# A change to a kernel

A Trainium2 kernel in raw Bass. Each change is traced through the code before it is run; then its result is given, and at the end why.

## The inputs

From the reference program:

~~~python
D_MODEL = 1024
BATCH = 1
SEQ = 256
DEPTH = 1
MEM_LEN = 256
EPS = 1e-6
HG_HEADS = 4
HG_FDIM = 128
HG_IDIM = 128
HG_WIDTH = HG_HEADS * HG_IDIM
GLA_HEADS = 4
GLA_KDIM = 64
GLA_VDIM = 128
GLA_WIDTH = GLA_HEADS * GLA_VDIM
GLA_GATE_RANK = 16
GLA_GATE_NORMALIZER = 16.0
MIX_WIDTH = HG_WIDTH + GLA_WIDTH
CHUNK = 64
IN_SPLITS = (HG_HEADS * HG_FDIM,
             HG_HEADS * HG_FDIM,
             HG_WIDTH,
             HG_WIDTH,
             GLA_HEADS * GLA_KDIM,
             GLA_HEADS * GLA_KDIM,
             GLA_WIDTH,
             GLA_WIDTH,
             GLA_GATE_RANK)
IN_WIDTH = sum(IN_SPLITS)
XA_HEADS = 4
XA_HDIM = D_MODEL // XA_HEADS
N_EXPERTS = 32
TOP_K = 4
D_EXPERT = D_MODEL
SWIGLU_LIMIT = 7.0
SWIGLU_ALPHA = 1.702
MOE_BLOCK = 256
kernel_name = "hybrid_hgrn2_gla_xattn_moe"
_drawn_inputs = setup_inputs
def setup_inputs(seed: int = 0) -> dict:
    key = jax.random.key(seed)
    ks = jax.random.split(key, 24)
    f32 = jnp.float32
    nrm = lambda k, shape, scale: jax.random.normal(k, shape, f32) * scale
    gain = lambda k, shape: 1.0 + 0.05 * jax.random.normal(k, shape, f32)
    L, D, E, F = DEPTH, D_MODEL, N_EXPERTS, D_EXPERT
    return {
        "x": nrm(ks[0], (BATCH, SEQ, D), 1.0),
        "mem": nrm(ks[1], (BATCH, MEM_LEN, D), 1.0),
        "norm_mix_w": gain(ks[2], (L, D)),
        "w_in": nrm(ks[3], (L, D, IN_WIDTH), D ** -0.5),
        "hg_lb_logits": nrm(ks[4], (L + 1, HG_HEADS * HG_FDIM), 0.1),
        "hg_onorm_w": gain(ks[5], (L, HG_IDIM)),
        "gla_w_gk2": nrm(ks[6], (L, GLA_GATE_RANK, GLA_HEADS * GLA_KDIM), GLA_GATE_RANK ** -0.5),
        "gla_b_gk": nrm(ks[7], (L, GLA_HEADS * GLA_KDIM), 0.1),
        "gla_onorm_w": gain(ks[8], (L, GLA_VDIM)),
        "w_out": nrm(ks[9], (L, MIX_WIDTH, D), MIX_WIDTH ** -0.5),
        "norm_xa_w": gain(ks[10], (L, D)),
        "norm_mem_w": gain(ks[11], (L, D)),
        "w_xq": nrm(ks[12], (L, D, D), D ** -0.5),
        "w_xkv": nrm(ks[13], (L, D, 2 * D), D ** -0.5),
        "w_xo": nrm(ks[14], (L, D, D), D ** -0.5),
        "norm_moe_w": gain(ks[15], (L, D)),
        "w_router": nrm(ks[16], (L, D, E), D ** -0.5),
        "b_router": nrm(ks[17], (L, E), 0.01),
        "w_gate_up": nrm(ks[18], (L, E, D, 2 * F), D ** -0.5),
        "b_gate_up": nrm(ks[19], (L, E, 2 * F), 0.01),
        "w_down": nrm(ks[20], (L, E, F, D), F ** -0.5),
        "b_down": nrm(ks[21], (L, E, D), 0.01),
        "norm_final_w": gain(ks[22], (D,)),
    }
def setup_inputs(seed=0):
    import zlib
    import numpy as np
    out = dict(_drawn_inputs(seed))
    spreads = {}
    factors = {'hg_lb_logits': 3.645,
     'norm_xa_w': 8.0,
     'b_gate_up': 8.0,
     'b_down': 8.0,
     'b_router': 3.085}
    for name, (base, spread) in spreads.items():
        noise = np.random.default_rng([zlib.crc32(name.encode()), seed]).standard_normal(out[name].shape)
        drawn = base * np.exp(spread * noise) if base else spread * noise
        out[name] = __import__('jax').numpy.asarray(drawn.astype(out[name].dtype))
    for name, factor in factors.items():
        out[name] = (out[name] * factor).astype(out[name].dtype)
    return out
~~~

## The kernel

This version passes the check below. Parts that the changes do not touch are left out, as marked.

~~~python
from contextlib import ExitStack
import numpy as np
import concourse.bass as bass
from concourse import mybir
F32 = mybir.dt.float32
BF16 = mybir.dt.bfloat16
I32 = mybir.dt.int32
U32 = mybir.dt.uint32
ALU = mybir.AluOpType
ACT = mybir.ActivationFunctionType
AX = mybir.AxisListType
P = 128
D = 1024
T = 256
NT = T // P
KT = D // P
EPS = 1e-6
CHUNK = 64
VD = 128
HEADS = 4
QT = 6
GKD = 64
# ... lines 23 to 26 left out
E = 32
TOPK = 4
LIMIT = 7.0
ALPHA = 1.702
ROWS = 64
MAXB = T // ROWS
CHUNKS = 12
# ... lines 34 to 40 stand in the diff
          ("w_xkv", 3 * PW, "xv11"), ("w_xq", 0, "xq1"), ("w_xq", PW, "xq3"), ("w_xo", 0, "xo01"), ("w_xo", PW, "xo11")]
LEVELS = [1, 2, 4, 8, 16, 32, 64, 128]
def four(name):
    return [f"{name}{t}{h}" for t in range(2) for h in range(2)]
def level_jobs(s):
    return [f"lv{s}_h{t}" for t in range(NT if s < P else 1)] + [f"lv{s}_g{half}" for half in range(2)]
JOBS = (four("xT") + ["hf0", "hf1", "glr", "z"] + four("mT") + ["hq0", "hq1", "fT0", "fT1", "b0", "b1", "b2", "gq", "gk"]
        + ["hi0", "hi1"] + level_jobs(1) + ["gv0", "gv1"] + level_jobs(2) + ["hg0", "hg1"] + level_jobs(4)
        + ["gg0", "gg1"] + level_jobs(8) + ["xk0", "xk1"] + level_jobs(16) + ["xk2"] + level_jobs(32)
# ... lines 50 to 60 stand in the diff
def build(nc, A, out):
    ctx = ExitStack()
    with ctx:
        ctx.enter_context(nc.allow_non_contiguous_dma("small vectors are laid out by feature"))
        def sb(name, cols, dt=F32, rows=P):
            return ctx.enter_context(nc.sbuf_tensor(name, [rows, cols], dt))
        sem = {n: ctx.enter_context(nc.semaphore(n)) for n in SEMS}
# ... lines 68 to 71 left out
        early_in = [ctx.enter_context(nc.semaphore(f"early_in{k}")) for k in range(EARLY)]
        chunk_in = [ctx.enter_context(nc.semaphore(f"chunk_in{k}")) for k in range(CHUNKS)]
        banks = [ctx.enter_context(nc.psum_tensor(f"bank{b}", [P, 512], F32)) for b in range(8)]
        ring = sb("ring", CHUNKS * 2048)
# ... lines 76 to 94 stand in the diff
        stat = sb("stat", 96)
        idx8 = sb("idx8", NT * 8, U32)
        table = sb("table", 3 * E + 1, I32, rows=1)
        def fm(t, off=0):
            return t[:, off:off + KT * T].rearrange("p (k t) -> p k t", t=T)
        def tm(t, off=0, n=D):
            return t[:, off:off + NT * n].rearrange("p (t n) -> p t n", n=n)
        x_res = tm(x_res_t)
        hT, yT, aT, oT = fm(region1), fm(region1), fm(region1), fm(region1)
        memT, h2T = fm(region2), fm(region2)
        f_tok = tm(region3, 0, 512)
# ... lines 106 to 112 stand in the diff
        squares = region6[:, 1024:2048]
        gates = tm(region6)
        rest = tm(region6)
        probsT = region6[:, :].rearrange("p (h m t) -> p h m t", h=XH, m=2)
        qT = region7[:, 0:1536].rearrange("p (k t) -> p k t", t=T)
        kT = region7[:, 1536:3072].rearrange("p (k t) -> p k t", t=T)
        bT = region7[:, 3072:4608].rearrange("p (k t) -> p k t", t=T)
        w_glr = region7[:, 3072:3200].rearrange("p (k n) -> p k n", n=RANK)
# ... lines 121 to 127 stand in the diff
        act_t, g_t, u_t, sg_t, yb = (region7[:, c:c + 512] for c in range(1664, 4224, 512))
        w_router = region7[:, 1024:1280].rearrange("p (k n) -> p k n", n=E)
        b_router = region7[:, 1280:1280 + E]
        xn, h2 = tm(region10), tm(region10)
        R = r_t[:, :].rearrange("p (a k t) -> p a k t", a=2, t=T)
        qxT = fm(r_t)
        h2_parts = r_t[:, :].bitcast(BF16).rearrange("p (i t n) -> p i t n", i=3, t=NT)
        o_tok = r_t[:, 0:NT * D].rearrange("p (t n) -> p t n", n=D)
        S = s_t[:, :].rearrange("p (h a i) -> p h a i", h=2 * HEADS, a=3)
        def S_gla(half):
            return S[:, HEADS + half::2, :, :]
        g_tok = tm(s_t, 0, 768)
        sig_f = tm(s_t, 1536, 512)
        l_z = tm(s_t, 2560, 256)
        xv0, xv1 = tm(tmp_t, 0, 512), tm(s_t, 0, 512)
        tmp = tmp_t[:, :].rearrange("p (a n) -> p a n", a=2)
# ... lines 144 to 151 stand in the diff
        rstd = stat[:, 0:8]
        ssq = stat[:, 8:16]
        hsq = stat[:, 16:32].rearrange("p (t h) -> p t h", t=NT)
        hrms = stat[:, 64:80].rearrange("p (t h) -> p t h", t=NT)
        newton = stat[:, 80:96].rearrange("p (a n) -> p a n", a=2)
# ... lines 157 to 164 stand in the diff
        def panel(n):
            s = n % SLOTS
            return ring[:, s * 4096:(s + 1) * 4096].rearrange("p (k n) -> p k n", n=PW)
        def chunk(k):
            return ring[:, k * 2048:(k + 1) * 2048]
        def bank_of(job):
            return banks[JOBS.index(job) % 8]
        def wait_full(eng, job):
            n = JOBS.index(job)
            eng.wait_ge(bank_full[n % 8], n // 8 + 1)
# ... lines 175 to 177 left out
        def taken(ins, job):
            ins.then_inc(bank_taken[JOBS.index(job) % 8], 1)
# ... lines 180 to 185 left out
        def _(sp):
            for t in range(NT):
                sp.dma_start(x_res[:, t, :], A["x"][0, t * P:(t + 1) * P, :]).then_inc(x_in[t], 16)
            sp.dma_start(w_mix, by_feature(A["norm_mix_w"][0])).then_inc(sem["w_mix_in"], 16)
            weight = {"w_in": A["w_in"], "w_xkv": A["w_xkv"], "w_out": A["w_out"], "w_xq": A["w_xq"], "w_xo": A["w_xo"]}
            for n, (name, c0, _) in enumerate(PANELS):
                if n >= SLOTS:
                    wait_full(sp, PANELS[n - SLOTS][2])
                src = weight[name][0, :, c0:c0 + PW].rearrange("(k p) n -> p k n", p=P)
                sp.dma_start(panel(n), src).then_inc(panel_in[n % SLOTS], 16)
                if n == 0:
                    sp.dma_start(lb2, A["hg_lb_logits"].rearrange("(o a) n -> o a n", o=1).broadcast_to([P, 2, 512])).then_inc(sem["lb_in"], 16)
                    sp.dma_start(w_glr, A["w_in"][0, :, C_GLR:C_GLR + RANK].rearrange("(k p) n -> p k n", p=P)).then_inc(sem["glr_in"], 16)
                    sp.dma_start(gk2, A["gla_w_gk2"][0]).then_inc(sem["glr_in"], 16)
                    sp.dma_start(gk_bias, A["gla_b_gk"].broadcast_to([P, 256])).then_inc(sem["gk_bias_in"], 16)
                    sp.dma_start(mem_raw, A["mem"][0].rearrange("(t p) n -> p t n", p=P)).then_inc(sem["mem_in"], 16)
            def load_chunk(e, k, dst=None, signal=None):
                dst = chunk(k) if dst is None else dst
                if k < GU_CHUNKS:
                    src = A["w_gate_up"][0, e, k * P:(k + 1) * P, :]
                else:
                    j = k - GU_CHUNKS
                    src = A["w_down"][0, e, 2 * j * P:(2 * j + 2) * P, :].rearrange("(a p) n -> p a n", p=P)
                    dst = dst.rearrange("p (a n) -> p a n", a=2)
                sp.dma_start(dst, src).then_inc(chunk_in[k] if signal is None else signal, 16)
# ... lines 211 to 217 stand in the diff
                if job in slots:
# ... lines 219 to 230 stand in the diff
            used = used_before(1)
            for k in range(CHUNKS):
                sp.wait_ge(sem["chunk_used"], used + (k + 1))
                load_chunk(2 if k < EARLY else 1, k)
            with sp.Fori(2, E - 1) as e:
                used = used_before(e)
                for k in range(EARLY, CHUNKS):
                    sp.wait_ge(sem["chunk_used"], used + (k + 1))
                    load_chunk(e, k)
                used = used_before(e + 1)
                for k in range(EARLY):
                    sp.wait_ge(sem["chunk_used"], used + (k + 1))
                    load_chunk(e + 1, k)
            used = used_before(E - 1)
# ... lines 245 to 254 stand in the diff
            def link(ins):
                steps[0] += 1
                ins.then_inc(sem["pool_step"], 1)
                pool.wait_ge(sem["pool_step"], steps[0])
            link(pool.memset(ident[:, :], 0.0))
            link(pool.affine_select(out=ident[:, :], in_=ident[:, :], compare_op=ALU.not_equal, fill=1.0, base=0,
                                    pattern=[[-1, P]], channel_multiplier=1))
            link(pool.memset(ones[:, :], 1.0))
            link(pool.affine_select(out=tri[:, :], in_=ones[:, :], compare_op=ALU.is_ge, fill=0.0, base=0,
                                    pattern=[[1, P]], channel_multiplier=-1))
# ... lines 265 to 270 stand in the diff
            pool.dma_start(w_moe, by_feature(A["norm_moe_w"][0])).then_inc(sem["vec_in"], 16)
            pool.dma_start(w_xa, by_feature(A["norm_xa_w"][0])).then_inc(sem["vec_in"], 16)
            pool.dma_start(onorm[:, 0:VD], A["hg_onorm_w"].broadcast_to([P, VD])).then_inc(sem["vec_in"], 16)
            pool.dma_start(onorm[:, VD:2 * VD], A["gla_onorm_w"].broadcast_to([P, VD])).then_inc(sem["vec_in"], 16)
            for n, s in enumerate(LEVELS[:-1]):
                m = masks[:, n, :].rearrange("p (b a r) -> p b a r", a=2, r=s)
                link(pool.memset(masks[:, n, :], 0.0))
                link(pool.memset(m[:, :, 1, :], 1.0))
                link(pool.affine_select(out=m[:, :, 1, :], in_=m[:, :, 1, :], compare_op=ALU.is_ge, fill=0.0, base=0,
                                        pattern=[[-2 * s, P // (2 * s)], [0, s]], channel_multiplier=1))
                pool.affine_select(out=m[:, :, 1, :], in_=m[:, :, 1, :], compare_op=ALU.is_gt, fill=0.0, base=s,
                                   pattern=[[2 * s, P // (2 * s)], [0, s]], channel_multiplier=-1).then_inc(sem["masks_ready"], 1)
            for job in ("b0", "b1", "b2"):
                wait_full(pool, job)
            pool.memset(s_t[:, :], 0.0).then_inc(sem["s_zeroed"], 1)
            wait_full(pool, "diag")
            pool.dma_start(w_router, A["w_router"][0].rearrange("(k p) n -> p k n", p=P)).then_inc(sem["router_in"], 16)
            pool.dma_start(b_router, A["b_router"].broadcast_to([P, E])).then_inc(sem["router_in"], 16)
            for job in level_jobs(64):
                wait_taken(pool, job)
            pool.dma_start(norm_row, A["norm_moe_w"].broadcast_to([P, D])).then_inc(sem["moe_row_in"], 16)
            pool.memset(yb, 0.0).then_inc(sem["yb_ready"], 1)
# ... lines 293 to 308 stand in the diff
            def begin(job):
                n = done[0]
                assert JOBS[n] == job, (JOBS[n], job)
                if n >= 8:
                    wait_taken(pe, JOBS[n - 8])
                return banks[n % 8]
            def end(ins):
                ins.then_inc(bank_full[done[0] % 8], 1)
                done[0] += 1
# ... lines 318 to 344 left out
            def level(n):
# ... lines 346 to 355 left out
                for half in range(2):
                    bk = begin(f"lv{s}_g{half}")
                    for h in range(2):
                        rows = R[GKD * half:GKD * (half + 1), n % 2, HEADS + h, :]
# ... lines 360 to 364 left out
            normed_transposes("xT", x_res, x_diag, sem["x_diag"])
# ... lines 366 to 370 left out
            pe.wait_ge(sem["glr_in"], 32)
# ... lines 372 to 459 left out
            normed_transposes("aT", x_res, x1_diag, sem["x1_diag"])
# ... lines 461 to 478 left out
            for h in range(XH):
                pe.wait_ge(sem["p_ready"], 2 * (h // 2) + 2)
# ... lines 481 to 501 left out
            pe.wait_ge(sem["router_in"], 32)
            for t in range(NT):
                pe.wait_ge(sem["x2_diag"], t + 1)
                transposes("eT", t, x_res, x2_diag[:, t, :])
                for h in range(2):
                    wait_taken(pe, f"eT{t}{h}")
                bk = begin(f"router{t}")
# ... lines 509 to 516 stand in the diff
                for half in range(2):
                    pe.matmul(bank_y[t][half][:, :], zeros[:, 0:P], zeros, start=True, stop=False, skip_group_check=True)
            pe.wait_ge(sem["chosen_ready"], NT)
            bk = begin("rank")
            pe.matmul(bk[:, 0:E], strict[:, :], chosen[:, 0, :], start=True, stop=True)
            pe.matmul(bk[:, E:2 * E], ones[:, :], chosen[:, 0, :], start=True, stop=False)
            end(pe.matmul(bk[:, E:2 * E], strict[:, :], chosen[:, 1, :], start=False, stop=True))
# ... lines 524 to 554 stand in the diff
                with pe.Fori(0, blocks) as c:
                    w1 = pe.snap(first + c + 1)
                    pe.wait_ge(sem["sel_ready"], w1)
                    for k in range(KT):
                        for i in range(3):
                            for t in range(NT):
                                last = pe.matmul(bank_a[:, k * ROWS:(k + 1) * ROWS], h2_parts[:, i, t, k * P:(k + 1) * P],
                                                 sel[:, t, :], start=(i == 0 and t == 0), stop=(i == 2 and t == NT - 1),
# ... lines 563 to 569 stand in the diff
                        wk = places[k]
                        last = pair(bank_g, xbT[:, k, :], wk[:, 0:D], False, k == KT - 1)
                        if k == KT - 1:
                            last.then_inc(sem["gate_done"], 1)
                        pair(bank_u, xbT[:, k, :], wk[:, D:2 * D], False, k == KT - 1).then_inc(sem["chunk_used"], 1)
                    pe.wait_ge(sem["yb_ready"], w1)
                    scatter()
# ... lines 577 to 588 left out
                    for j in range(CHUNKS - GU_CHUNKS):
                        pe.wait_ge(*arrivals[GU_CHUNKS + j])
                        for a in range(2):
                            f = 2 * j + a
                            last = pair(bank_d, actT[:, f, :], places[GU_CHUNKS + j][:, a * D:(a + 1) * D], f == 0, f == KT - 1)
                        last.then_inc(sem["chunk_used"], 1)
            ring_places = [chunk(k) for k in range(CHUNKS)]
            expert(0, ring_places, [(chunk_in[k], 16) for k in range(CHUNKS)])
            expert(1, [early[k][:, 0:2 * D] for k in range(EARLY)] + ring_places[EARLY:],
                   [(early_in[k], 16) for k in range(EARLY)] + [(chunk_in[k], 32) for k in range(EARLY, CHUNKS)])
            with pe.Fori(2, E) as e:
                n_early, n_late = pe.snap(16 * e), pe.snap(16 * e + 16)
# ... lines 601 to 607 stand in the diff
                return nc.scalar.activation(out_, in_, func, **kw)
            def rows_squared(src, i, t, signal):
                fn(squares, src[:, t, :], ACT.Square, accum_out=ssq[:, i + t:i + t + 1]).then_inc(signal, 1)
                act.wait_ge(signal, t + 1)
            def take(job, dst, src=None, **kw):
                wait_full(act, job)
                src = bank_of(job)[:, :] if src is None else src
                taken(fn(dst, src, ACT.Copy, **kw), job)
            def tiles(job, n):
                return bank_of(job)[:, :].rearrange("p (k t) -> p k t", t=n)
            for t in range(NT):
                act.wait_ge(x_in[t], 16)
                rows_squared(x_res, 0, t, sem["x_squared"])
            act.wait_ge(sem["mem_in"], 16)
            for t in range(NT):
                rows_squared(mem_raw, 2, t, sem["mem_squared"])
            act.wait_ge(sem["lb_diff"], 1)
            fn(lb2[:, 0, :], lb2[:, 0, :], ACT.Sigmoid).then_inc(sem["lb_sigmoid"], 1)
# ... lines 626 to 630 left out
            fn(ez, ez, ACT.Exp).then_inc(sem["z_exp"], 1)
            act.wait_ge(sem["z_exp"], 1)
            fn(l_z, ez, ACT.Ln, bias=1.0).then_inc(sem["z_ln"], 1)
            for t in range(NT):
                act.wait_ge(sem["f_ready"], t + 1)
                fn(g_tok[:, t, 0:512], f_tok[:, t, :], ACT.Ln).then_inc(sem["lnf_ready"], 1)
            for i in range(2):
                wait_full(act, f"hq{i}")
                fn(tmp[:, i, :], bank_of(f"hq{i}")[:, :], ACT.Sigmoid).then_inc(sem["hq_sigmoid"], 1)
# ... lines 640 to 643 left out
            def decay(n):
                act.wait_ge(sem["r_diff"], n + 1)
                fn(R[:, n % 2], R[:, n % 2], ACT.Exp).then_inc(sem["r_exp"], 1)
            def gate_sigmoid(name, i):
                for t in range(NT):
# ... lines 649 to 653 left out
                    fn(tmp[:, t, :], bank_of(f"{name}{t}")[:, :], ACT.Sigmoid).then_inc(sem["gate_sigmoid"], 1)
# ... lines 655 to 682 left out
            for t in range(NT):
                for h in range(2):
                    wait_taken(act, f"out{h}{t}")
                rows_squared(x_res, 4, t, sem["x1_squared"])
# ... lines 687 to 689 left out
            for h in range(2):
                for t in range(NT):
                    job = f"sc{t}{h}"
                    act.wait_ge(sem["neg_max"], 2 * h + t + 1)
                    for i in range(2):
                        a = 2 * h + i
                        ins = fn(probs[:, t, a, :], bank_of(job)[:, i * T:(i + 1) * T], ACT.Exp,
# ... lines 697 to 703 left out
            for t in range(NT):
                for h in range(2):
                    wait_taken(act, f"xo{h}{t}")
                rows_squared(x_res, 6, t, sem["x2_squared"])
            def cut(i, t):
                if i == 0:
                    act.wait_ge(sem["h2_ready"], t + 1)
                else:
                    act.wait_ge(sem["rest_ready"], (i - 1) * NT + t + 1)
                fn(h2_parts[:, i, t], (h2 if i == 0 else rest)[:, t, :], ACT.Copy).then_inc(sem["part_ready"], 1)
            def gate_exps(t):
                act.wait_ge(sem["gate_max"], t + 1)
                fn(gate_ex[:, t, :], logits[:, t, :], ACT.Exp, bias=ngmax[:, t:t + 1]).then_inc(sem["gate_exps"], 1)
# ... lines 717 to 725 left out
            wait_taken(act, "table")
            with act.Fori(0, E) as e:
                blocks = act.value_load(table[0:1, bass.ds(e, 1)], min_val=1, max_val=MAXB)
                first = act.value_load(table[0:1, bass.ds(e + E, 1)], min_val=0, max_val=MAXB * E)
                with act.Fori(0, blocks) as c:
                    w1 = act.snap(first + c + 1)
                    act.wait_ge(sem["xb_psum"], w1)
                    fn(xbT, bank_a[:, :].rearrange("p (k r) -> p k r", r=ROWS), ACT.Copy).then_inc(sem["xb_ready"], 1)
                    act.wait_ge(sem["g_clamped"], w1)
                    fn(sg_t, g_t, ACT.Sigmoid, scale=ALPHA).then_inc(sem["sig_ready"], 1)
                    act.wait_ge(sem["comb_psum"], w1)
                    fn(combT, bank_d[:, 0:T], ACT.Copy).then_inc(sem["comb_ready"], 1)
                    act.wait_ge(sem["actT_psum"], w1)
                    fn(actT.rearrange("p (h i) r -> p i h r", h=2), bank_a[:, :].rearrange("p (i h r) -> p i h r", h=2, r=ROWS),
                       ACT.Copy).then_inc(sem["actT_ready"], 1)
# ... lines 741 to 748 stand in the diff
            steps = [0]
            def link(ins):
                steps[0] += 1
                ins.then_inc(sem["dve_step"], 1)
                dve.wait_ge(sem["dve_step"], steps[0])
            def tiles(job, n):
                return bank_of(job)[:, :].rearrange("p (k t) -> p k t", t=n)
            def inv_rms(dst, src, n):
                w = src.shape[1]
                a, t = newton[:, 0, 0:w], newton[:, 1, 0:w]
                link(v.tensor_scalar(src, src, 1.0 / n, EPS, ALU.mult, ALU.add))
                v.tensor_scalar(a, src, -0.5, None, ALU.mult)
                link(v.tensor_scalar(dst.bitcast(I32), src.bitcast(I32), 1, None, ALU.arith_shift_right))
                link(v.tensor_scalar(dst.bitcast(I32), dst.bitcast(I32), -1.0, float(0x5F3759DF), ALU.mult, ALU.add))
                for _ in range(3):
                    if w == 1:
                        link(v.scalar_tensor_tensor(t, dst, dst, a, ALU.mult, ALU.mult))
                    else:
                        link(v.tensor_tensor(t, dst, dst, ALU.mult))
                        link(v.tensor_tensor(t, t, a, ALU.mult))
                    link(v.scalar_tensor_tensor(dst, t, 1.5, dst, ALU.add, ALU.mult))
            def norm_diag(t, i, squared, diag, signal):
                dve.wait_ge(squared, t + 1)
                inv_rms(rstd[:, i + t:i + t + 1], ssq[:, i + t:i + t + 1], D)
                v.tensor_scalar(diag[:, t, :], ident[:, :], rstd[:, i + t:i + t + 1], None, ALU.mult).then_inc(signal, 1)
# ... lines 774 to 785 left out
            dve.wait_ge(sem["w_mix_in"], 16)
            weigh("xT", hT, w_mix)
            dve.wait_ge(sem["lb_in"], 16)
            v.tensor_tensor(lb2[:, 0, :], lb2[:, 0, :], lb2[:, 1, :], ALU.subtract).then_inc(sem["lb_diff"], 1)
# ... lines 790 to 793 left out
            for t in range(NT):
                wait_taken(dve, f"hf{t}")
                link(v.tensor_tensor(f_tok[:, t, :], lb2[:, 1, :], sig_f[:, t, :], ALU.mult))
                v.tensor_tensor(f_tok[:, t, :], f_tok[:, t, :], lb2[:, 0, :], ALU.add).then_inc(sem["f_ready"], 1)
            dve.wait_ge(sem["gk_bias_in"], 16)
            wait_full(dve, "z")
            ins = v.tensor_tensor(zb, tiles("z", 256), gk_bias.unsqueeze(1).broadcast_to([P, NT, 256]), ALU.add)
            taken(ins, "z")
            wait_taken(dve, "z")
            v.scalar_tensor_tensor(ez, zb, -1.0, zb, ALU.mult, ALU.min).then_inc(sem["z_abs"], 1)
            dve.wait_ge(sem["vec_in"], 80)
            weigh("mT", memT, w_mem)
            dve.wait_ge(sem["z_ln"], 1)
            v.scalar_tensor_tensor(g_tok[:, :, 512:768], zb, 0.0, l_z, ALU.min, ALU.subtract).then_inc(sem["g_ready"], 1)
# ... lines 808 to 819 left out
            def differences(n):
# ... lines 821 to 825 left out
                if s < CHUNK:
# ... lines 827 to 830 left out
                    v.tensor_tensor(r2, b2, last, ALU.subtract).then_inc(sem["r_diff"], 1)
# ... lines 832 to 836 left out
                if s == CHUNK:
                    for c in (0, 2):
                        v.tensor_tensor(r[:, :, c, :], end_of(c), b[:, :, c, :], ALU.subtract)
                        ins = v.tensor_copy(r[:, :, c + 1, :], b[:, :, c + 1, :])
                else:
# ... lines 842 to 845 left out
                    ins = v.tensor_tensor(r[:, :, 0, :], r[:, :, 0, :], end_of(1), ALU.add)
                ins.then_inc(sem["r_diff"], 1)
            def decayed(n):
# ... lines 849 to 854 left out
                v.tensor_tensor(r2, r2, q2, ALU.mult).then_inc(sem["r_ready"], 1)
# ... lines 856 to 868 left out
            def gate(name, g):
                for t in range(NT):
# ... lines 871 to 876 left out
                    v.tensor_tensor(d4, d4, onorm[:, g * VD:(g + 1) * VD].unsqueeze(1).broadcast_to([P, HEADS, VD]),
                                    ALU.mult).then_inc(sem["gate_ready"], 1)
# ... lines 879 to 895 left out
            v.tensor_tensor(R[:, 0], qT, kT, ALU.mult).then_inc(sem["r_ready"], 1)
            wait_taken(dve, "diag")
            for t in range(NT):
                for g, group in enumerate("hg"):
                    job = f"o{t}{group}"
                    wait_full(dve, job)
                    for h in range(HEADS):
                        hh = g * HEADS + h
                        ins = v.scalar_tensor_tensor(o_tok[:, t, hh * VD:(hh + 1) * VD], v_tok[:, t, hh * VD:(hh + 1) * VD],
# ... lines 905 to 913 left out
                v.tensor_tensor(ot, ot, gates[:, t, :], ALU.mult).then_inc(sem["y_ready"], 1)
# ... lines 915 to 924 left out
            for h in range(2):
                for t in range(NT):
                    wait_full(dve, f"sc{t}{h}")
                    v.tensor_reduce(nmax[:, t, 2 * h:2 * h + 2], tiles(f"sc{t}{h}", T), AX.X, ALU.max,
                                    negate=True).then_inc(sem["neg_max"], 1)
            for h in range(2):
                for t in range(NT):
# ... lines 932 to 935 left out
                    v.tensor_tensor(p2, p2, r.unsqueeze(2).broadcast_to([P, 2, T]), ALU.mult).then_inc(sem["p_ready"], 1)
            def experts_input(t):
                v.scalar_tensor_tensor(h2[:, t, :], x_res[:, t, :], rstd[:, 6 + t:7 + t], norm_row, ALU.mult,
                                       ALU.mult).then_inc(sem["h2_ready"], 1)
            def choose(t):
# ... lines 941 to 944 left out
                v.tensor_scalar(ngmax[:, t:t + 1], top8[:, t, 0:1], -1.0, None, ALU.mult).then_inc(sem["gate_max"], 1)
                link(v.max_index(idx8[:, t * 8:(t + 1) * 8], top8[:, t, :], logits[:, t, :]))
                link(v.tensor_copy(idxf[:, t, :], idx8[:, t * 8:(t + 1) * 8]))
                for r in range(TOPK):
                    if r == 0:
                        link(v.tensor_scalar(chosen[:, t, :], iota[:, 0:E], idxf[:, t, r:r + 1], None, ALU.is_equal))
                    else:
                        ins = v.scalar_tensor_tensor(chosen[:, t, :], iota[:, 0:E], idxf[:, t, r:r + 1], chosen[:, t, :],
# ... lines 953 to 955 left out
                ins.then_inc(sem["chosen_ready"], 1)
            add_rows("xo", 0)
            norm_diag(0, 6, sem["x2_squared"], x2_diag, sem["x2_diag"])
            dve.wait_ge(sem["moe_row_in"], 16)
# ... lines 960 to 962 left out
            norm_diag(1, 6, sem["x2_squared"], x2_diag, sem["x2_diag"])
            experts_input(1)
            weigh_tile("eT", 1, h2T, w_moe)
            v.memset(selg[:, :, :], 0.0)
# ... lines 967 to 972 stand in the diff
            for m in range(2, MAXB):
                ins = v.scalar_tensor_tensor(nb_col, count, float(m * ROWS), nb_col, ALU.is_gt, ALU.add)
                if m < MAXB - 1:
                    link(ins)
            taken(ins, "count")
            wait_full(dve, "rank")
            ins = v.scalar_tensor_tensor(rank_m, bank_of("rank")[:, 0:NT * E].rearrange("p (t e) -> p t e", e=E), 1.0, chosen,
                                         ALU.add, ALU.mult)
            taken(ins, "rank")
# ... lines 982 to 1007 stand in the diff
                    dve.wait_ge(sem["gate_done"], w1)
                    v.tensor_scalar(g_t, bank_g[:, :], LIMIT, None, ALU.min).then_inc(sem["g_clamped"], 1)
                    dve.wait_ge(sem["chunk_used"], dve.snap(CHUNKS * w1 - (CHUNKS - GU_CHUNKS)))
                    v.tensor_scalar(u_t, bank_u[:, :], LIMIT, -LIMIT, ALU.min, ALU.max).then_inc(sem["u_clamped"], 1)
                    for t in range(NT):
                        for half in range(2):
                            ins = v.tensor_scalar(selg[:, t, half * ROWS:(half + 1) * ROWS], rows, rank_m[:, t, bass.ds(e, 1)],
                                                  gate_tok[:, t, bass.ds(e, 1)], ALU.is_equal, ALU.mult)
                    ins.then_inc(sem["selg_ready"], 1)
                    dve.wait_ge(sem["u_clamped"], w1)
                    v.scalar_tensor_tensor(u_t, u_t, 1.0, g_t, ALU.add, ALU.mult).then_inc(sem["up_gated"], 1)
# ... lines 1019 to 1035 stand in the diff
def kernel(**inputs):
    import concourse.bacc as bacc
    from concourse.bass_utils import run_bass_kernel_spmd
# ... lines 1039 to 1048 left out
~~~

## The check

Each version is built for the chip and then run in the instruction-level simulator with its race detector on. The run must end, and the outputs must be finite and agree with the reference within bounds. A version can fail by a data race, a semaphore race, a deadlock, NaN or inf, wrong values, a read of memory that it has not written, or a refusal by the build. The simulator fills memory that was never written with NaN and refuses most reads of bytes that still belong to an earlier tile.

## Change 1, to the kernel above

~~~diff
--- before.py
+++ after.py
@@ -34,7 +34,7 @@
 GU_CHUNKS = KT
 PW = 512
 SLOTS = 6
-EARLY = 6
+EARLY = 8
 PANELS = [("w_in", C_HF, "hf1"), ("w_in", C_HQ, "hq1"), ("w_in", C_GQ, "gk"), ("w_in", C_HI, "hi1"),
           ("w_in", C_GV, "gv1"), ("w_in", C_HG, "hg1"), ("w_in", C_GG, "gg1"), ("w_xkv", 0, "xk1"),
           ("w_xkv", PW, "xk3"), ("w_xkv", 2 * PW, "xv01"), ("w_out", 0, "out01"), ("w_out", PW, "out11"),
@@ -50,11 +50,11 @@
         + level_jobs(64) + ["xv00", "xv01"] + level_jobs(128) + ["diag", "o0h", "o0g", "o1h", "o1g", "xv10"]
         + ["yT00", "yT01", "out00", "yT10", "yT11", "out10", "out01", "out11", "xk3"] + four("aT") + ["xq0", "xq1", "xq2", "xq3"]
         + ["sc00", "sc10", "sc01", "sc11", "xv11", "pT0", "pT1", "pT2", "pT3", "pv0", "pv1", "pv2", "pv3"]
-        + ["xo00", "xo10", "xo01", "xo11", "eT00", "eT01", "router0", "eT10", "eT11", "router1", "rank", "count", "table", "gT"])
-SEMS = """w_mix_in mem_in vec_in lb_in glr_in gk_bias_in router_in moe_row_in final_row_in bias_in
+        + ["xo00", "xo10", "xo01", "xo11", "eT00", "eT01", "router0", "eT10", "eT11", "router1", "rank", "count", "gT", "table"])
+SEMS = """w_mix_in mem_in vec_in lb_in glr_in gk_bias_in router_in moe_row_in final_row_in down_bias_in gu_bias_in
  consts_ready masks_ready s_zeroed x_squared x_diag mem_squared mem_diag lb_diff lb_sigmoid f_ready lnf_ready
  z_abs z_exp z_ln g_ready hq_sigmoid r_diff r_exp r_ready gate_sigmoid gate_ready y_ready x1_squared x1_diag
- neg_max p_ready x2_squared x2_diag h2_ready gate_max gate_exps chosen_ready gates_ready up_gated part_ready rest_ready
+ neg_max p_ready x2_squared x2_diag gu_bias_ready h2_ready gate_max gate_exps chosen_ready gates_ready up_gated part_ready rest_ready
  dve_step pool_step sel_ready xb_psum xb_ready comb_psum comb_ready gate_done
  g_clamped u_clamped sig_ready act_ready selg_ready chunk_used actT_psum actT_ready yb_ready
  scattered out_summed out_squared out_ready stored""".split()
@@ -76,19 +76,20 @@
         x_res_t = sb("x_res", NT * D)
         region1 = sb("region1", KT * T)
         region2 = sb("region2", KT * T)
-        region3 = sb("region3", KT * T)
+        region3_tmp = sb("region3_tmp", KT * T + 1024)
+        region3, tmp_t = region3_tmp[:, 0:KT * T], region3_tmp[:, KT * T:]
         region5 = sb("region5", NT * D)
         region6 = sb("region6", NT * D)
         region7 = sb("region7", 3 * QT * T)
         region10 = sb("region10", NT * D)
         r_t = sb("r_levels", 2 * QT * T)
-        s_t = sb("s_matrices", 2 * HEADS * 3 * P)
-        tmp_t = sb("tmp", 1024)
-        row_t = sb("rows", 1024)
+        s_rows = sb("s_rows", 2 * HEADS * 3 * P + 1024)
+        s_t, row_t = s_rows[:, 0:2 * HEADS * 3 * P], s_rows[:, 2 * HEADS * 3 * P:]
         ident = sb("ident", P)
         tri = sb("tri", P)
         strict = sb("strict", P)
         ones = sb("ones", P)
+        ident3 = sb("ident3", E)
         iota = sb("iota", T)
         onorm = sb("onorm", 2 * VD)
         cols = sb("norm_cols", 4 * KT)
@@ -106,7 +107,8 @@
         zb = tm(region3, 1024, 256)
         ez = tm(region3, 1536, 256)
         xkT = fm(region3)
-        b_gu = region3[:, 0:2 * D]
+        b_gu = region3[:, 0:D].bitcast(BF16)
+        b_gu_raw = region3_tmp[:, D:3 * D]
         mem_raw, v_tok = tm(region5), tm(region5)
         probs = region5[:, :].rearrange("p (t h m) -> p t h m", t=NT, h=XH)
         lb2 = region6[:, 0:1024].rearrange("p (a n) -> p a n", a=2)
@@ -121,7 +123,7 @@
         gk2 = region7[0:RANK, 3200:3456]
         glrT = region7[0:RANK, 3456:3712]
         sel = region7[:, 0:NT * ROWS // 2].bitcast(BF16).rearrange("p (t r) -> p t r", t=NT)
-        one_hot = region7[:, 64:64 + ROWS]
+        one_hot = region7[:, 64:64 + ROWS // 2].bitcast(BF16)
         selg = region7[:, 128:384].rearrange("p (t r) -> p t r", t=NT)
         combT = region7[:, 384:640]
         xbT, actT = (region7[:, c:c + KT * ROWS].rearrange("p (k r) -> p k r", r=ROWS) for c in (640, 1152))
@@ -144,8 +146,9 @@
         gk_bias = tmp_t[:, 0:256]
         x_diag, mem_diag = tm(tmp_t, 512, P), tm(tmp_t, 768, P)
         x1_diag, x2_diag = tm(s_t, 2048, P), tm(s_t, 2304, P)
-        small = tmp_t
-        early = [region5, s_t, region1, region2, region10, region6]
+        small = region7[:, 1664:2176]
+        early = [region5[:, :], s_rows[:, 0:2 * D], region1[:, :], b_gu_raw, s_rows[:, 2 * D:4 * D],
+                 region2[:, :], region10[:, :], region6[:, :]]
         masks = row_t[:, 0:(len(LEVELS) - 1) * P].rearrange("p (l i) -> p l i", i=P)
         norm_row = row_t[:, :]
         w_mix, w_xa, w_mem, w_moe = (cols[:, i * KT:(i + 1) * KT] for i in range(4))
@@ -157,8 +160,8 @@
         dots = stat[:, 32:48].rearrange("p (t h) -> p t h", t=NT)
         nmax = stat[:, 48:56].rearrange("p (t h) -> p t h", t=NT)
         psums = stat[:, 56:64].rearrange("p (t h) -> p t h", t=NT)
-        logits, chosen, gate_ex, gate_tok, rank_m = (small[:, c:c + NT * E].rearrange("p (t e) -> p t e", t=NT)
-                                                     for c in range(0, 320, 64))
+        logits, chosen, gate_ex = (small[:, c:c + NT * E].rearrange("p (t e) -> p t e", t=NT) for c in range(0, 192, 64))
+        gate_tok, rank_m = (region7[:, c:c + NT * E].rearrange("p (t e) -> p t e", t=NT) for c in (4224, 4288))
         top8, idxf = (small[:, c:c + NT * 8].rearrange("p (t e) -> p t e", t=NT) for c in (320, 336))
         gsum, ngmax, nb_col = small[:, 352:354], small[:, 354:356], small[0:E, 356:357]
         table_f = small[0:1, 360:360 + 3 * E]
@@ -211,7 +214,7 @@
             def load_early(k):
                 load_chunk(1, k, early[k][:, 0:2 * D], early_in[k])
             slots = {PANELS[n][2]: n % SLOTS for n in range(len(PANELS) - SLOTS, len(PANELS))}
-            places = {"pT3": [0], "pv3": [1], "xo11": [2], "router1": [3]}
+            places = {"pT3": [0], "pv3": [1], "xo11": [2, 3], "eT11": [4], "router1": [5]}
             for job in JOBS:
                 if job in slots or job in places:
                     wait_full(sp, job)
@@ -219,12 +222,16 @@
                     load_chunk(0, 2 * slots[job])
                     load_chunk(0, 2 * slots[job] + 1)
                 for k in places.get(job, []):
+                    if k == 3:
+                        sp.wait_ge(sem["gu_bias_ready"], 1)
+                    if k == 4:
+                        sp.wait_ge(sem["h2_ready"], NT)
                     load_early(k)
             sp.wait_ge(sem["part_ready"], NT)
             sp.wait_ge(sem["rest_ready"], NT)
-            load_early(4)
+            load_early(6)
             sp.wait_ge(sem["part_ready"], 3 * NT)
-            load_early(5)
+            load_early(7)
             wait_taken(sp, "table")
             def used_before(e):
                 return sp.value_load(table[0:1, bass.ds(e + 2 * E, 1)], min_val=0, max_val=CHUNKS * MAXB * E)
@@ -245,10 +252,13 @@
             for k in range(EARLY, CHUNKS):
                 sp.wait_ge(sem["chunk_used"], used + (k + 1))
                 load_chunk(E - 1, k)
-            for t in range(NT):
-                sp.wait_ge(sem["out_ready"], t + 1)
-                sp.dma_start(out[0, t * P:(t + 1) * P, :], xn[:, t, :]).then_inc(sem["stored"], 16)
-            sp.wait_ge(sem["stored"], 16 * NT)
+            sp.dma_start(norm_row, A["norm_final_w"].rearrange("(o n) -> o n", o=1).broadcast_to([P, D])).then_inc(sem["final_row_in"], 16)
+            for t in range(NT):
+                for h in range(2):
+                    sp.wait_ge(sem["out_ready"], 2 * t + h + 1)
+                    sp.dma_start(out[0, t * P:(t + 1) * P, h * 512:(h + 1) * 512],
+                                 xn[:, t, h * 512:(h + 1) * 512]).then_inc(sem["stored"], 16)
+            sp.wait_ge(sem["stored"], 16 * 2 * NT)
         @block.gpsimd
         def _(pool):
             steps = [0]
@@ -265,6 +275,10 @@
             link(pool.memset(tri[0:CHUNK, CHUNK:P], 0.0))
             link(pool.affine_select(out=strict[:, :], in_=ones[:, :], compare_op=ALU.is_gt, fill=0.0, base=0,
                                     pattern=[[1, P]], channel_multiplier=-1))
+            link(pool.memset(ident3[:, :], 0.0))
+            for i in range(3):
+                link(pool.affine_select(out=ident3[:, :], in_=ident3[:, :], compare_op=ALU.not_equal, fill=1.0, base=-i * E,
+                                        pattern=[[-1, E]], channel_multiplier=1))
             pool.iota(iota[:, :], pattern=[[1, T]], base=0, channel_multiplier=0,
                       allow_small_or_imprecise_dtypes=True).then_inc(sem["consts_ready"], 1)
             pool.dma_start(w_mem, by_feature(A["norm_mem_w"][0])).then_inc(sem["vec_in"], 16)
@@ -293,16 +307,26 @@
             pool.wait_ge(sem["yb_ready"], 1)
             for half in range(2):
                 pool.dma_start(yb[half * ROWS:half * ROWS + E, :],
-                               A["b_down"][0, :, half * 512:(half + 1) * 512]).then_inc(sem["bias_in"], 16)
-            wait_full(pool, "sc11")
-            link(pool.memset(b_gu, 0.0))
-            pool.dma_start(b_gu[0:E, :], A["b_gate_up"][0]).then_inc(sem["bias_in"], 16)
+                               A["b_down"][0, :, half * 512:(half + 1) * 512]).then_inc(sem["down_bias_in"], 16)
+            wait_full(pool, "pv3")
+            for i in range(3):
+                pool.dma_start(b_gu_raw[i * E:(i + 1) * E, :], A["b_gate_up"][0]).then_inc(sem["gu_bias_in"], 16)
+            pool.memset(b_gu[3 * E:P, 0:512], 0.0)
+            pool.wait_ge(sem["gu_bias_in"], 48)
+            link(pool.tensor_copy(b_gu[0:3 * E, :], b_gu_raw[0:3 * E, :]))
+            for i in (1, 2):
+                for j in range(i, 3):
+                    g = slice(j * E, (j + 1) * E)
+                    link(pool.tensor_tensor(b_gu_raw[g, :], b_gu_raw[g, :], b_gu[g, :], ALU.subtract))
+                    ins = pool.tensor_copy(b_gu[g, :], b_gu_raw[g, :])
+                    if (i, j) != (2, 2):
+                        link(ins)
+            ins.then_inc(sem["gu_bias_ready"], 1)
+            pool.wait_ge(sem["gu_bias_ready"], 1)
             for i, src in enumerate((h2, rest)):
                 for t in range(NT):
                     pool.wait_ge(sem["part_ready"], i * NT + t + 1)
                     pool.tensor_tensor(rest[:, t, :], src[:, t, :], h2_parts[:, i, t], ALU.subtract).then_inc(sem["rest_ready"], 1)
-            pool.wait_ge(sem["h2_ready"], NT)
-            pool.dma_start(norm_row, A["norm_final_w"].rearrange("(o n) -> o n", o=1).broadcast_to([P, D])).then_inc(sem["final_row_in"], 16)
         @block.tensor
         def _(pe):
             done = [0]
@@ -509,8 +533,8 @@
                 for k in range(KT):
                     last = pe.matmul(bk[:, 0:E], h2T[:, k, t * P:(t + 1) * P], w_router[:, k, :], start=(k == 0), stop=(k == KT - 1))
                 end(last)
-            pe.wait_ge(sem["bias_in"], 48)
-            zeros = b_gu[E:2 * E, 0:256].bitcast(BF16)
+            pe.wait_ge(sem["gu_bias_ready"], 1)
+            zeros = b_gu[3 * E:P, 0:512]
             for t in range(NT):
                 wait_taken(pe, f"router{t}")
             for t in range(NT):
@@ -524,31 +548,32 @@
             bk = begin("count")
             pe.matmul(bk[0:E, 0:1], chosen[:, 0, :], ones[:, 0:1], start=True, stop=False)
             end(pe.matmul(bk[0:E, 0:1], chosen[:, 1, :], ones[:, 0:1], start=False, stop=True))
+            pe.wait_ge(sem["gates_ready"], 1)
+            bk = begin("gT")
+            for t in range(NT):
+                last = pe.transpose(bk[:, t * P:(t + 1) * P], selg[:, t, :], ident[:, :])
+            end(last)
             wait_taken(pe, "count")
             bk = begin("table")
             pe.matmul(bk[0:1, 0:E], nb_col, ident[0:E, 0:E], start=True, stop=True)
             end(pe.matmul(bk[0:1, E:2 * E], nb_col, strict[0:E, 0:E], start=True, stop=True))
-            pe.wait_ge(sem["gates_ready"], 1)
-            bk = begin("gT")
-            for t in range(NT):
-                last = pe.transpose(bk[:, t * P:(t + 1) * P], selg[:, t, :], ident[:, :])
-            end(last)
             for job in JOBS[-4:]:
                 wait_taken(pe, job)
             pe.wait_ge(sem["part_ready"], 3 * NT)
-            pe.wait_ge(sem["bias_in"], 48)
+            pe.wait_ge(sem["down_bias_in"], 32)
             def pair(bk, lhs, w, start, stop):
                 for half in range(2):
                     last = pe.matmul(bk[half * ROWS:(half + 1) * ROWS, :], lhs, w[:, half * 512:(half + 1) * 512],
                                      start=start, stop=stop, skip_group_check=True)
                 return last
-            def scatter():
+            def scatter(signal=None):
                 for t in range(NT):
                     for half in range(2):
                         rows = slice(half * ROWS, (half + 1) * ROWS)
                         last = pe.matmul(bank_y[t][half][:, :], combT[rows, t * P:(t + 1) * P], yb[rows, :],
                                          start=False, stop=False, skip_group_check=True)
-                return last
+                    if signal is not None:
+                        last.then_inc(signal, 1)
             def expert(e, places, arrivals):
                 blocks = pe.value_load(table[0:1, bass.ds(e, 1)], min_val=1, max_val=MAXB)
                 first = pe.value_load(table[0:1, bass.ds(e + E, 1)], min_val=0, max_val=MAXB * E)
@@ -563,7 +588,7 @@
                                                  skip_group_check=True)
                     last.then_inc(sem["xb_psum"], 1)
                     for bk, c0 in ((bank_g, 0), (bank_u, D)):
-                        pair(bk, one_hot, b_gu[:, c0:c0 + D], True, False)
+                        pair(bk, one_hot[0:3 * E, :], b_gu[0:3 * E, c0:c0 + D], True, False)
                     pe.wait_ge(sem["xb_ready"], w1)
                     for k in range(GU_CHUNKS):
                         pe.wait_ge(*arrivals[k])
@@ -601,7 +626,7 @@
                 expert(e, ring_places, [(chunk_in[k], n_early if k < EARLY else n_late) for k in range(CHUNKS)])
             total = pe.value_load(table[0:1, 3 * E:3 * E + 1], min_val=E, max_val=MAXB * E)
             pe.wait_ge(sem["yb_ready"], pe.snap(total + 1))
-            scatter().then_inc(sem["scattered"], 1)
+            scatter(sem["scattered"])
         @block.scalar
         def _(act):
             def fn(out_, in_, func, **kw):
@@ -741,8 +766,12 @@
                     act.wait_ge(sem["chunk_used"], act.snap(CHUNKS * w1))
                     fn(yb, bank_d[:, :], ACT.Copy).then_inc(sem["yb_ready"], 1)
             for t in range(NT):
-                act.wait_ge(sem["out_summed"], 2 * t + 2)
-                rows_squared(x_res, 0, t, sem["out_squared"])
+                for h in range(2):
+                    n = 2 * t + h
+                    act.wait_ge(sem["out_summed"], n + 1)
+                    fn(squares[:, 0:512], x_res[:, t, h * 512:(h + 1) * 512], ACT.Square,
+                       accum_out=ssq[:, 4 + n:5 + n]).then_inc(sem["out_squared"], 1)
+                    act.wait_ge(sem["out_squared"], n + 1)
         @block.vector
         def _(dve):
             v = nc.vector
@@ -967,6 +996,14 @@
             dve.wait_ge(sem["router_in"], 32)
             for t in range(NT):
                 choose(t)
+            dve.wait_ge(sem["chosen_ready"], NT)
+            dve.wait_ge(sem["gate_exps"], NT)
+            link(v.tensor_tensor(gate_tok, gate_ex, chosen, ALU.mult))
+            link(v.tensor_reduce(gsum, gate_tok, AX.X, ALU.add))
+            link(v.reciprocal(gsum, gsum))
+            link(v.tensor_tensor(gate_tok, gate_tok, gsum.unsqueeze(2).broadcast_to([P, NT, E]), ALU.mult))
+            v.tensor_copy(selg[:, :, :].rearrange("p t (h r) -> p t h r", h=2)[:, :, :, 0:E],
+                          gate_tok.unsqueeze(2).broadcast_to([P, NT, 2, E])).then_inc(sem["gates_ready"], 1)
             wait_full(dve, "count")
             count = bank_of("count")[0:E, 0:1]
             link(v.tensor_scalar(nb_col, count, float(ROWS), 1.0, ALU.is_gt, ALU.add))
@@ -982,26 +1019,20 @@
             wait_taken(dve, "rank")
             link(v.tensor_scalar(rank_m, rank_m, -1.0, None, ALU.add))
             wait_full(dve, "table")
-            link(v.tensor_copy(table_f[0:1, 0:2 * E], bank_of("table")[0:1, 0:2 * E]))
-            v.tensor_copy(table[0:1, 0:2 * E], table_f[0:1, 0:2 * E])
-            link(v.tensor_scalar(table_f[0:1, 2 * E:3 * E], table_f[0:1, E:2 * E], float(CHUNKS), -float(CHUNKS), ALU.mult, ALU.add))
+            rows = bank_of("table")[0:1, :]
+            v.tensor_copy(table_f[0:1, 0:2 * E], rows[0:1, 0:2 * E])
+            link(v.tensor_scalar(table_f[0:1, 2 * E:3 * E], rows[0:1, E:2 * E], float(CHUNKS), -float(CHUNKS), ALU.mult, ALU.add))
+            v.tensor_copy(table[0:1, 0:2 * E], rows[0:1, 0:2 * E])
             v.tensor_scalar(table[0:1, 2 * E:3 * E], table_f[0:1, 2 * E:3 * E], 0.0, None, ALU.max)
             taken(v.tensor_tensor(table[0:1, 3 * E:3 * E + 1], table_f[0:1, E - 1:E], table_f[0:1, 2 * E - 1:2 * E], ALU.add), "table")
             wait_taken(dve, "table")
-            dve.wait_ge(sem["gate_exps"], NT)
-            link(v.tensor_tensor(gate_tok, gate_ex, chosen, ALU.mult))
-            link(v.tensor_reduce(gsum, gate_tok, AX.X, ALU.add))
-            link(v.reciprocal(gsum, gsum))
-            link(v.tensor_tensor(gate_tok, gate_tok, gsum.unsqueeze(2).broadcast_to([P, NT, E]), ALU.mult))
-            v.tensor_copy(selg[:, :, :].rearrange("p t (h r) -> p t h r", h=2)[:, :, :, 0:E],
-                          gate_tok.unsqueeze(2).broadcast_to([P, NT, 2, E])).then_inc(sem["gates_ready"], 1)
             with dve.Fori(0, E) as e:
                 blocks = dve.value_load(table[0:1, bass.ds(e, 1)], min_val=1, max_val=MAXB)
                 first = dve.value_load(table[0:1, bass.ds(e + E, 1)], min_val=0, max_val=MAXB * E)
                 with dve.Fori(0, blocks) as c:
                     w1 = dve.snap(first + c + 1)
                     rows = iota[:, bass.ds(c * ROWS, ROWS)]
-                    v.tensor_copy(one_hot, ident[:, bass.ds(e, 1)].broadcast_to([P, ROWS]))
+                    v.tensor_copy(one_hot, ident3[:, bass.ds(e, 1)].broadcast_to([P, ROWS]))
                     for t in range(NT):
                         ins = v.tensor_scalar(sel[:, t, :], rows, rank_m[:, t, bass.ds(e, 1)], None, ALU.is_equal)
                     ins.then_inc(sem["sel_ready"], 1)
@@ -1019,17 +1050,27 @@
                     dve.wait_ge(sem["up_gated"], w1)
                     dve.wait_ge(sem["sig_ready"], w1)
                     v.tensor_tensor(act_t, u_t, sg_t, ALU.mult).then_inc(sem["act_ready"], 1)
-            dve.wait_ge(sem["scattered"], 1)
-            for t in range(NT):
+            def add_experts(t):
+                dve.wait_ge(sem["scattered"], t + 1)
                 for h in range(2):
                     dst = x_res[:, t, h * 512:(h + 1) * 512]
                     v.tensor_tensor(dst, dst, bank_y[t][h][:, :], ALU.add).then_inc(sem["out_summed"], 1)
+            def last_factor(t):
+                dve.wait_ge(sem["out_squared"], 2 * t + 2)
+                link(v.tensor_tensor(ssq[:, t:t + 1], ssq[:, 4 + 2 * t:5 + 2 * t], ssq[:, 5 + 2 * t:6 + 2 * t], ALU.add))
+                inv_rms(rstd[:, t:t + 1], ssq[:, t:t + 1], D)
+            def last_norm(t):
+                for h in range(2):
+                    c = slice(h * 512, (h + 1) * 512)
+                    v.scalar_tensor_tensor(xn[:, t, c], x_res[:, t, c], rstd[:, t:t + 1], norm_row[:, c], ALU.mult,
+                                           ALU.mult).then_inc(sem["out_ready"], 1)
+            add_experts(0)
+            last_factor(0)
+            add_experts(1)
             dve.wait_ge(sem["final_row_in"], 16)
-            dve.wait_ge(sem["out_squared"], NT)
-            inv_rms(rstd[:, 0:NT], ssq[:, 0:NT], D)
-            for t in range(NT):
-                v.scalar_tensor_tensor(xn[:, t, :], x_res[:, t, :], rstd[:, t:t + 1], norm_row, ALU.mult,
-                                       ALU.mult).then_inc(sem["out_ready"], 1)
+            last_norm(0)
+            last_factor(1)
+            last_norm(1)
 _INS = ["x", "mem", "norm_mix_w", "w_in", "hg_lb_logits", "hg_onorm_w", "gla_w_gk2", "gla_b_gk", "gla_onorm_w", "w_out",
         "norm_xa_w", "norm_mem_w", "w_xq", "w_xkv", "w_xo", "norm_moe_w", "w_router", "b_router", "w_gate_up",
         "b_gate_up", "w_down", "b_down", "norm_final_w"]
~~~

### Trace

1. Hunks in order.
 - `EARLY` goes from 6 to 8.
 - JOBS swaps `gT` and `table`. `bias_in` splits into `down_bias_in` and `gu_bias_in`, and `gu_bias_ready` is new.
 - region3 and tmp merge, s_t and rows merge, and `ident3` is new.
 - `b_gu` becomes bf16 over region3 columns 0:1024. `b_gu_raw` is region3_tmp columns 1024:3072. `one_hot` becomes bf16.
 - `small` moves to region7 1664:2176, and `early` gets eight places.
 - `gate_tok` and `rank_m` move to region7 4224:4352.
 - SP places and waits change. The final norm row moves to SP, and the store is halved.
 - Pool builds `ident3` and a three-term bias split.
 - PE takes new zeros, new waits, the job swap, a signalled scatter and a K=96 bias matmul.
 - ACT squares halves. DVE forms the gates earlier, reads the table from PSUM and has a new tail.

2. Does SBUF still fit? The columns are:
 - ring 24576; x_res, region1 and region2 6144; region3_tmp 3072; region5 and region6 4096;
 - region7 4608; region10 2048; r_t 3072; s_rows 4096;
 - four constants 512; ident3 32; iota 256; onorm 256; cols 32; stat 96; idx8 16; table 97.
 
 The sum is 53009 columns, or 212036 bytes. The usable size is about 212,800 bytes, so about 800 bytes remain. All `sb` lines are visible unless lines 68-71 hold one. Growth is only 128 bytes. Four more semaphores give roughly 115, below the 256 on the core, of which some are reserved.

3. Chunk bookkeeping with EARLY=8. Expert 0 uses the ring at 16. Expert 1 takes k=0..7 from `early_in[k]` at 16 and k=8..11 from `chunk_in` at 32. Expert 2 waits 32 for k<8, filled by `load_chunk(2 if k < EARLY else 1, k)`, and 48 for k>=8. At e=31 the early wait is 496: expert 0 plus experts 2..31 make 31 loads. The late wait is 512: 32 loads. Both match. GU_CHUNKS is 8, so every early chunk takes the [P,2048] branch, and all eight `early` entries are 2048 wide.

4. Is each early place free when loaded?
 - k=0, region5 after pT3: the probs transposes are done.
 - k=1, s_rows 0:2048 after pv3: xv1 has been read. The diags at 2048 and 2304 lie outside it.
 - k=2, region1 after xo11.
 - k=3, b_gu_raw after `gu_bias_ready`.
 - k=4, s_rows 2048:4096: this holds x2_diag, whose last reader is eT11, and norm_row, whose last reader is `experts_input(1)`. Both are covered by the eT11 wait and `sp.wait_ge(sem["h2_ready"], NT)`.
 - k=5, region2 after router1: h2T has been read.
 - k=6, region10 needs part_ready 2 and rest_ready 2: both readers of h2 are done.
 - k=7, region6 needs part_ready 6: the last cut of rest is done.

5. Could SP's new waits form a cycle? `gu_bias_ready` needs Pool past `wait_full(pool, "pv3")` plus its own DMAs. PE reaches pv3 without the early loads. The last six panels map to slots 5,0,1,2,3,4, so expert 0's chunks are issued by xo11. h2_ready needs DVE, the PE and ACT work that DVE waits for, and the Pool-issued moe row. No cycle.

6. b_gu occupies columns 0:1024 and raw 1024:3072, so they are disjoint. xkT was last read by sc11 and xv0 by pv1, so the pv3 wait frees both. Three DMAs fill rows 0:96 and the wait is for all 48. The copy gives hi in all groups. (1,1): raw becomes b-hi, b_gu mid. (1,2): the same for group 2. (2,2): raw minus mid, b_gu lo. Each subtract is linked, each copy but the last is linked, and the last raises `gu_bias_ready` once. The 96:128 memset has no increment of its own. Can PE see it unfinished? Each Q7 core finishes its share before taking the next instruction, and a later instruction completes only when all eight cores do, so later links cover it.

7. ident3: fill 1 where p - e - 32i = 0 for i=0,1,2. Column e has ones at e, 32+e and 64+e, so K=96 with `one_hot[0:3 * E, :]` sums hi+mid+lo. All 96 rows of both operands are written, and both are bf16. Lhs is 96x64, rhs 96x512 per half. one_hot takes columns 64:96, clear of sel (0:64) and selg (128). ident3 precedes the iota that raises consts_ready.

8. Zeros: `b_gu[3 * E:P, 0:512]` is 32 rows from partition 96, bf16, written by the memset of exactly those columns. The Trainium skill's TensorE page allows operand starts at 0/32/64/96, so K=32 at 96 is legal there. Whether the builder adds its own limit is not shown.

9. `small` in region7 1664:2176 overlaps act_t and old kT. kT's last printed read is the `R[:, 0]` product before diag. chosen is read by rank and count, and nb_col by table, all before DVE enters the loop through `wait_full(dve, "table")`. gate_ex was consumed by DVE. gate_tok and rank_m persist through the loop at 4224:4352, just past yb, which ends at 4224. bT there is dead.

10. Job swap. Numbering xo00 as 0, gT is 12 and table 13; the last four jobs use the same four banks as before. PE runs rank, count, `gates_ready`, gT, table, matching `begin`. DVE raises gates_ready before its count wait, needing chosen_ready 2 and gate_exps 2. ACT's printed gate_exps needs only gate_max. ACT's gT consumer is left out (717-725); both PE and ACT now meet gT before table, the same way round. `JOBS[-4:]` still covers all four.

11. Table rows: the DVE operands read one PSUM tensor each. table_f 0:64 has no link itself, but the following linked in-order op covers it before `table_f[E-1]` is read. Value 12*start-12 is unchanged, clamped at 0. The last op raises `taken`, after the other table writes.

12. Tail. `scatter(sem["scattered"])` adds one per t, so DVE reads bank_y[0] while PE writes bank_y[1], different banks. out_summed runs 1..4; ACT n=0..3 waits n+1 and writes ssq[4+n]. `last_factor(0)` waits 2 and adds 4,5; `last_factor(1)` waits 4 and adds 6,7. inv_rms at width 1 takes the same form as `norm_diag`. out_ready rises t0h0, t0h1, t1h0, t1h1; SP waits 2t+h+1, and stored reaches 64. The in-loop `scatter()` uses no return value.

13. The final norm row now overwrites early[4]'s columns. SP issues it after `used_before(E - 1)` plus 12, long after expert 1's chunk 4 was consumed, and norm_row's previous reader was covered at k=4. DVE waits final_row_in before `last_norm(0)`.

14. yb: two DMAs after the memset, and `down_bias_in` 32 is waited before the first scatter. gu_bias has its own counter, so no partial sum can be mistaken.

15. No fault stands. The riskiest new access is the early load of chunk 4 over x2_diag and norm_row, closed by eT11's `wait_full` with `sp.wait_ge(sem["h2_ready"], NT)`. Remaining doubt lies in the partition-96 matmul under the builder, the margin of about 800 bytes and the unseen ACT lines. The forecast is a pass.

Verdict before the run: it passes the check (chance of passing: 86 in 100).

### Result

The version passed the check.

## Why change 1 passed

A near version failed with a data race:

~~~text
RaceCondition: Single-core race (core 0)
READ(region7) without proper synchronization with prior op WRITE(region7) which is DVE instruction #282, but this READ is only synchronized with DVE instructions through #281.
[cut]
~~~

From that version to this one:

~~~diff
--- before.py
+++ after.py
@@ -997,4 +997,5 @@
             for t in range(NT):
                 choose(t)
+            dve.wait_ge(sem["chosen_ready"], NT)
             dve.wait_ge(sem["gate_exps"], NT)
             link(v.tensor_tensor(gate_tok, gate_ex, chosen, ALU.mult))
~~~

The weakest place is the gate block moved up to follow `choose(t)`. Its first operation, `link(v.tensor_tensor(gate_tok, gate_ex, chosen, ALU.mult))`, reads `chosen` in region7. The last write of `chosen` for each tile carries `ins.then_inc(sem["chosen_ready"], 1)` and no `link`. `gate_exps` does not cover tile 1's: ACT's exponentials wait for `gate_max`, raised before that tile's `chosen` writes. The line that holds is `dve.wait_ge(sem["chosen_ready"], NT)`, reaching 2.

The near version differs by that line alone. Its message reports a region7 read ordered with DVE only through #281 while the write is #282: likely the last `chosen` write of tile 1, since the message does not name the pair.

Before the change the same multiply came after `wait_full(dve, "count")`, and PE issues rank and count after `pe.wait_ge(sem["chosen_ready"], NT)`, so the order came through PE.

The deciding rule, that DVE issue order does not make a same-engine write visible, stands in the message and in the Trainium skill's VectorE page, which measured stale reads on trn2 between consecutive operations. Here the multiply is the next Vector instruction after the write, so stale `chosen` values on the chip are plausible, though not run.

The trace in hindsight. Step 10 comes nearest: "needing chosen_ready 2 and gate_exps 2", and it notes that `gate_exps` "needs only gate_max". It never asks which write `chosen_ready` orders, and step 15 ranks the early load of chunk 4 as riskiest, so the real risk was listed but not weighed. The recount of step 2 gives 53009 columns, 212036 bytes and about 800 spare. The result settles its fit and the builder's acceptance of the partition-96 matmul of step 8. Step 10's ACT order for gT and table rests on left-out lines; the run shows no deadlock there.

To carry over. When a block of Vector operations moves ahead of a wait on another engine, check for each operand whether that wait was what ordered its last unlinked write, and whether the remaining waits are raised after that write or before it.
